# A change to a kernel

A Trainium2 kernel in raw Bass. Each change is traced through the code before it is run; then its result is given, and at the end why.

## The inputs

From the reference program:

~~~python
D_MODEL = 1024
BATCH = 1
SEQ = 512
DEPTH = 2
CHUNK = 64
RMS_EPS = 1e-6
S5_WIDTH = 512
S5_GROUP_CH = 16
S5_GROUPS = S5_WIDTH // S5_GROUP_CH
S5_STATE = 64
ML_HEADS = 4
ML_HEAD_DIM = 128
ML_WIDTH = ML_HEADS * ML_HEAD_DIM
ML_CONV = 4
AB_IN = S5_WIDTH + 3 * ML_WIDTH
AB_OUT = S5_WIDTH + ML_WIDTH
SWA_Q_HEADS = 16
SWA_KV_HEADS = 2
SWA_GROUP = SWA_Q_HEADS // SWA_KV_HEADS
SWA_HEAD_DIM = 64
SWA_WINDOW = 128
SWA_WIN_CHUNKS = SWA_WINDOW // CHUNK
SWA_QKV = (SWA_Q_HEADS + 2 * SWA_KV_HEADS) * SWA_HEAD_DIM
N_REL_BUCKETS = 32
REL_MAX_DIST = 128
D_FF = 2816
FFN_CONV = 3
N_EVEN = (DEPTH + 1) // 2
N_ODD = DEPTH // 2
kernel_name = 'hybrid_s5_mlstm_swa_convffn'
~~~

The reference program's inputs, by name, type and shape:

~~~text
x: float32 [1, 512, 1024]
rel_bias: float32 [32, 16]
norm_mix_g: float32 [2, 1024]
norm_ffn_g: float32 [2, 1024]
norm_final_g: float32 [1024]
ffn_w_up: float32 [2, 1024, 5632]
ffn_conv_w: float32 [2, 3, 2816]
ffn_conv_b: float32 [2, 2816]
ffn_w_down: float32 [2, 2816, 1024]
ab_w_in: float32 [1, 1024, 2048]
s5_log_dt: float32 [1, 32]
s5_a_re: float32 [1, 32, 64]
s5_a_im: float32 [1, 32, 64]
s5_b_re: float32 [1, 32, 64, 16]
s5_b_im: float32 [1, 32, 64, 16]
s5_c_re: float32 [1, 32, 16, 64]
s5_c_im: float32 [1, 32, 16, 64]
s5_d: float32 [1, 512]
s5_w_glu: float32 [1, 512, 512]
ml_conv_w: float32 [1, 4, 512]
ml_conv_b: float32 [1, 512]
ml_w_q: float32 [1, 4, 128, 128]
ml_w_k: float32 [1, 4, 128, 128]
ml_w_gates: float32 [1, 1536, 8]
ml_b_gates: float32 [1, 8]
ml_norm_g: float32 [1, 512]
ab_w_out: float32 [1, 1024, 1024]
swa_w_qkv: float32 [1, 1024, 1280]
swa_b_qkv: float32 [1, 1280]
swa_sinks: float32 [1, 16]
swa_w_o: float32 [1, 1024, 1024]
~~~

## The kernel

This version passes the check below. Parts that the changes do not touch are left out, as marked.

~~~python
from contextlib import ExitStack
import numpy as np
import concourse.bass as bass
from concourse import mybir
P = 128
SEQ = 512
DM = 1024
KB = DM // P
D_FF = 2816
FJ = D_FF // P
HEADS = 4
SB = SEQ // P
GROUPS, GCH, STATE = 32, 16, 64
PAIRS = GROUPS // 2
CH = P // GCH
NCH = SEQ // CH
SUP = 8
HALF_CH = NCH // 2
# ... lines 19 to 44 left out
RAWS, RING = 2, 4
# ... lines 46 to 69 left out
class Steps:
    def __init__(self, sem):
        self.sem, self.n, self.i, self.per = sem, 0, None, 0
    def up(self, ins):
        ins.then_inc(self.sem, 1)
        self.n += 1
# ... lines 76 to 82 left out
def build(nc, wstream, xT, params, bc, consts, band, outT, u_scratch):
# ... lines 84 to 86 left out
    def sem(name):
        return ctx.enter_context(nc.semaphore(name))
    top = [nc.sbuf_base + (-nc.sbuf_base) % 64]
    def at(name, shape, offset, dt=f32):
        return nc.alloc_sbuf_tensor_at(name, shape, dt, offset=offset)
# ... lines 92 to 97 left out
    raw = sb("raw", [P, RAWS, 8 * P])
    whi = sb("whi", [P, RING, 8 * P], f32r)
# ... lines 100 to 104 left out
    ident, later = con[:, 0, :], con[:, 1, :]
# ... lines 106 to 111 left out
    sum_hi, sum_lo = (at(n, [P, SEQ], sq_at + k, f32r) for n, k in (("sum_hi", 0), ("sum_lo", 2048)))
    ssum_at = top[0]
# ... lines 114 to 119 left out
    def cols(name, parts=P):
        o, n = COLS[name]
        return prm[0:parts, o:o + n]
    base = top[0]
    end = nc.sbuf_usable_end
    def plan(*items, start=base):
        o, out = start, []
        for name, shape, dt in items:
            out.append(at(name, shape, o, dt))
            o += size(shape)
        assert o <= end, (items[0][0], o - end)
        return out
    h_at = end - size([P, KB, SEQ]) - (end - size([P, KB, SEQ])) % 64
    h = at("h", [P, KB, SEQ], h_at)
    ahi, alo, gpad, cbuf, sbuf, vbuf, abuf = plan(
# ... lines 135 to 137 left out
    F2 = [P, PAIRS, P]
    F4 = [P, 2, PAIRS, P]
    (ff, gg, qT, kT, uc, uperm, xchi, xclo, sigo, xs, ksb) = plan(
# ... lines 141 to 143 left out
        ("xs", [P, 2, PAIRS, NCH], f32), ("ksb", [P, GROUPS, GCH], f32))
# ... lines 145 to 149 left out
    toep = at("toep", [P, CH, GROUPS, GCH], gg_at)
    gtmp = at("gtmp", [P, 2, PAIRS, GCH], base)
    gsig = at("gsig", [P, 4, SEQ], base)
    xin = at("xin", [P, KB, SEQ], m1_at)
    m1re = at("m1re", F2, xc_at)
    m1im = at("m1im", F2, xc_at + 8192)
    ga = at("ga", [P, 4, SEQ], m1_at)
    ysb = at("ysb", [P, 2, CH, 8, GCH], m1_at + 8192)
    vT = at("vT", [P, HEADS, SEQ], v_at)
    hb = at("hb", [P, 2, SEQ], v_at)
    otok = at("otok", [P, 2, SB, P], v_at + 4096)
    vtok = at("vtok", [P, HEADS, SB, P + 1], xc_at)
    past_v = xc_at + size([P, HEADS, SB, P + 1])
    yaf = at("yaf", [P, 4, SEQ], xc_at)
    lfs = at("lf", [32 + HEADS, SEQ], past_v)
    f_rows = slice(32, 32 + HEADS)
    lf = lfs[f_rows, :]
    arow = at("arow", [HEADS, SEQ], xc_at + 8192 + 4096)
# ... lines 168 to 181 stand in the diff
    uprod = at("uprod", [P, 2, PAIRS, HALF_CH], gg_at + 4096)
    xr = at("xr", [P, 2, 2, PAIRS, HALF_CH], gg_at + 8192)
    kt = at("kt", [P, SEQ], tail + 4096)
    dmask = at("dmask", [P, SEQ], pt_at)
    skipb = at("skipb", [GCH, SEQ], ssum_at - 2048)
    rtmp = at("rtmp", [P, 2, 2, PAIRS, GCH], tail + 4096 + 2112)
    fre, fim = ff[:, 0, :, :], ff[:, 1, :, :]
    gre, gim = gg[:, 0, :, :], gg[:, 1, :, :]
    (aq, akd, avT, vwin, bandsb, sbuf2, pbuf, ptb, ohi, olo, st) = plan(
        ("aq", [P, 8, SEQ], f32), ("akd", [P, 2, WIN + SEQ], f32), ("avT", [P, WIN + SEQ], f32),
        ("vwin", [P, NC, P], f32), ("bandsb", [P, QH, P], f32), ("sbuf2", [P, 2, 4, KW], f32),
        ("pbuf", [P, 4, 4, KW], f32), ("ptb", [P, 2, SEQ], f32), ("ohi", [P, 8, SEQ], f32r),
        ("olo", [P, 8, SEQ], f32r), ("st", [P, 4, 3, 4], f32))
    assert base + 5 * 16384 + 4096 <= h_at
    outb = at("outb", [P, KB, SEQ], xn_at)
    bank = [ctx.enter_context(nc.psum_tensor(f"bank{b}", [P, SEQ], f32)) for b in range(8)]
    raw_in = [sem(f"raw_in{s}") for s in range(RAWS)]
    half_in = [sem(f"half_in{t}") for t in range(RING)]
    gain_in, half_hi, half_lo = sem("gain_in"), sem("half_hi"), sem("half_lo")
    hi_done, lo_done = sem("hi_done"), sem("lo_done")
    tile_used = sem("tile_used")
    out_freed = sem("out_freed")
    params_in, con_in, bc_in, band_in = sem("params_in"), sem("con_in"), sem("bc_in"), sem("band_in")
    x_in = [sem(f"x_in{k}") for k in range(KB)]
    consts_set = sem("consts_set")
    pads_set = sem("pads_set")
    sq_done, acc_done = sem("sq_done"), sem("acc_done")
# ... lines 209 to 226 left out
    absf_done, expf_done, lnf_done, rows_done, sum_rows, floor_cols = (sem(n) for n in (
        "absf_done", "expf_done", "lnf_done", "rows_done", "sum_rows", "floor_cols"))
# ... lines 229 to 239 left out
    g0_done, g_mid, q_done, q_evac, k_evac, f_done = (sem(n) for n in (
        "g0_done", "g_mid", "q_done", "q_evac", "k_evac", "f_done"))
    kt_copied, kt_ready = sem("kt_copied"), sem("kt_ready")
    c_negated, f_last = sem("c_negated"), sem("f_last")
# ... lines 244 to 250 stand in the diff
    kdup_in = sem("kdup_in")
    qkv_done, vwin_ready, vwin_copied = sem("qkv_done"), sem("vwin_ready"), sem("vwin_copied")
    asc_ready, asc_read, asc_done, aexp_done, anorm_done, apt_ready, apt_copied, ao_ready = (sem(n) for n in (
        "asc_ready", "asc_read", "asc_done", "aexp_done", "anorm_done", "apt_ready", "apt_copied", "ao_ready"))
# ... lines 255 to 274 left out
    def _(sp):
        pairs_of = wstream[0:T_END - 1].rearrange("(r s) p f -> r s p f", s=RAWS)
        sp.dma_start(prm[:, 0:NFIRST], params[:, 0:NFIRST]).then_inc(gain_in, 16)
        for k in range(KB):
            sp.dma_start(xin[:, k, :], xT[:, k, :]).then_inc(x_in[k], 16)
            if k < 4:
                part = slice(512 * (k % 2), 512 * (k % 2) + 512)
                sp.dma_start(raw[:, k // 2, part], wstream[k // 2][:, part]).then_inc(
                    raw_in[k // 2] if k % 2 else half_in[k // 2], 16)
            if k == 4:
                sp.dma_start(prm[:, NFIRST:NCOL], params[:, NFIRST:NCOL]).then_inc(params_in, 16)
        for t in (2, 3):
            for k in range(2):
                part = slice(512 * k, 512 * k + 512)
                if k:
                    sp.wait_ge(lo_done, t - 1)
                else:
                    sp.wait_ge(half_lo, t - 1)
                sp.dma_start(raw[:, t % RAWS, part], wstream[t][:, part]).then_inc(
                    raw_in[t % RAWS] if k else half_in[t], 16)
        sp.dma_start(con[:, :, :], consts).then_inc(con_in, 16)
        def load(t, s, need):
            sp.wait_ge(lo_done, need)
            sp.dma_start(raw[:, s, :], wstream[t]).then_inc(raw_in[s], 16)
        def loads(t0, t1):
            with sp.Fori(t0 // 2, t1 // 2) as r:
                need0, need1 = sp.snap(r * 2 - 1), sp.snap(r * 2)
                sp.wait_ge(lo_done, need0)
                sp.dma_start(raw[:, 0, :], pairs_of[r, 0]).then_inc(raw_in[0], 16)
                sp.wait_ge(lo_done, need1)
                sp.dma_start(raw[:, 1, :], pairs_of[r, 1]).then_inc(raw_in[1], 16)
        sp.dma_start(bcp[:, :, :], bc).then_inc(bc_in, 16)
        for t in range(4, 9):
            load(t, t % RAWS, t - 1)
# ... lines 309 to 351 left out
    def _(pool):
        steps = Steps(pool_step)
        G = nc.gpsimd
        def do(ins):
            steps.up(ins)
        def settle():
            pool.wait_ge(pool_step, steps.value())
        G.memset(ones[:, :], 1.0)
        G.memset(prm[:, NCOL:NCOL + 1], EPS)
        G.memset(mean_w, 1.0 / DM).then_inc(consts_set, 1)
        G.memset(xpad[:, 0:3], 0.0)
        G.memset(cdiag[:, :, :, :, :], 0.0)
        G.memset(xs[:, :, :, 0:1], 0.0).then_inc(pads_set, 1)
# ... lines 365 to 367 left out
        def add_square(n, m):
            pool.wait_ge(sq_done, n + 1)
            if m == 0:
                pool.wait_ge(mean_done, n // KB)
                G.tensor_copy(ssum[:, :], sq[:, m % 2, :]).then_inc(acc_done, 1)
            else:
                pool.wait_ge(acc_done, n)
                G.tensor_tensor(ssum[:, :], ssum[:, :], sq[:, m % 2, :], ALU.add).then_inc(acc_done, 1)
        pool.wait_ge(gain_in, 16)
# ... lines 377 to 400 left out
        G.tensor_tensor(den, Tt[:, 0, pole], Tt[:, 1, pole], ALU.add).then_inc(lam_sq, 1)
# ... lines 402 to 443 left out
        def wide(ap):
            return ap.unsqueeze(1).unsqueeze(3).to_broadcast([P, 2, PAIRS, GCH])
        def g_step(s, src, br, bi, last=None):
# ... lines 447 to 449 left out
            tt(gg[:, 0, :, s * GCH:(s + 1) * GCH], T5[:, 0], U5[:, 1], ALU.subtract)
            ins = G.tensor_tensor(gg[:, 1, :, s * GCH:(s + 1) * GCH], T5[:, 1], U5[:, 0], ALU.add)
            steps.up(ins) if last is None else ins.then_inc(last, 1)
# ... lines 453 to 456 left out
        Tq, Uq = (ptmp[:, k:k + 2, 0:8 * PAIRS].rearrange("p r (a b) -> p r a b", b=2 * PAIRS) for k in (0, 2))
        pool.wait_ge(g0_done, 1)
        settle()
        for n in (1, 2, 4):
            q_re, q_im = (qq[:, r, n - 1, :].unsqueeze(1).unsqueeze(1).to_broadcast([P, 2, n, 2 * PAIRS])
                          for r in range(2))
            tt(Tq[:, :, 0:n, :], qq[:, :, 0:n, :], q_re, ALU.mult)
            tt(Uq[:, :, 0:n, :], qq[:, :, 0:n, :], q_im, ALU.mult)
            settle()
            tt(qq[:, 0, n:2 * n, :], Tq[:, 0, 0:n, :], Uq[:, 1, 0:n, :], ALU.subtract)
            ins = G.tensor_tensor(qq[:, 1, n:2 * n, :], Tq[:, 1, 0:n, :], Uq[:, 0, 0:n, :], ALU.add)
            ins.then_inc(q_done, 1) if n == 4 else steps.up(ins)
# ... lines 469 to 472 left out
        for s in range(5, CH):
            g_step(s, gg[:, :, :, 0:GCH], qq[:, 0, s - 1, pole], qq[:, 1, s - 1, pole], g_built)
            pool.wait_ge(g_built, s - 4)
            settle()
        Z, Tz, Uz, radii = qq[:, :, CH - 1, turning], Tt[:, :, turning], Uu[:, :, turning], C[:, 0, turning]
# ... lines 478 to 483 left out
        tt(turn[:, :, :, 0], Z, both(Uz[:, 0, :]), ALU.mult)
        settle()
        tt(Tz, turn[:, :, :, 0], qq[:, :, CH - 1, pole], ALU.mult)
        settle()
        G.tensor_tensor(radii, Tz[:, 0, :], Tz[:, 1, :], ALU.add).then_inc(radius_done, 1)
        n = 1
        while n < HALF_CH:
            Tn, Un = (ptmp[:, k:k + 2, 0:n * PAIRS].rearrange("p r (a b) -> p r a b", b=n) for k in (0, 2))
            t_re, t_im = (turn[:, r:r + 1, :, n - 1:n].to_broadcast([P, 2, PAIRS, n]) for r in range(2))
            tt(Tn, turn[:, :, :, 0:n], t_re, ALU.mult)
            tt(Un, turn[:, :, :, 0:n], t_im, ALU.mult)
            settle()
            tt(turn[:, 0, :, n:2 * n], Tn[:, 0], Un[:, 1], ALU.subtract)
            tt(turn[:, 1, :, n:2 * n], Tn[:, 1], Un[:, 0], ALU.add)
# ... lines 498 to 501 left out
        tt(jump, turn[:, :, :, HALF_CH - 1], both(radii), ALU.mult)
        CC = bcp[:, 2:4, :].rearrange("p r (a b) -> p r a b", b=GCH)
# ... lines 504 to 506 left out
        for s in range(5, CH):
            tt(T5, CC, wide(qq[:, 0, s, pole]), ALU.mult)
            tt(U5, CC, wide(qq[:, 1, s, pole]), ALU.mult)
            settle()
            slot = slice(s * GCH, (s + 1) * GCH)
            tt(ff[:, 0, :, slot], T5[:, 0], U5[:, 1], ALU.add)
# ... lines 513 to 519 stand in the diff
                        cols("ddiag", GCH).unsqueeze(2).to_broadcast([GCH, GROUPS, GCH]),
                        ALU.mult).then_inc(skip_set, 1)
        def turned_by(dst, src, back, after_sum=0):
            tt(tprod[:, :, :, :], src, turn[:, 0:1, :, :].to_broadcast([P, 2, PAIRS, HALF_CH]), ALU.mult)
            if after_sum:
                pool.wait_ge(hms_added, after_sum)
            tt(uprod[:, :, :, :], src, turn[:, 1:2, :, :].to_broadcast([P, 2, PAIRS, HALF_CH]), ALU.mult)
            settle()
            tt(dst[:, 0], tprod[:, 0], uprod[:, 1], ALU.add if back else ALU.subtract)
            return G.tensor_tensor(dst[:, 1], tprod[:, 1], uprod[:, 0], ALU.subtract if back else ALU.add)
        part = [xs[:, :, :, HALF_CH * b:HALF_CH * (b + 1)] for b in range(2)]
# ... lines 531 to 533 left out
        for b in range(2):
            turned_by(xr[:, b], part[b], True).then_inc(turned, 1)
            pool.wait_ge(turned, b + 1)
            settle()
        end, head = xr[:, 0, :, :, HALF_CH - 1], xr[:, 1, :, :, 0]
        pool.wait_ge(turned_scan, 2)
        product(end, jump[:, 0, :], jump[:, 1, :], Tz, Uz)
        tt(Tz[:, 0, :], Tz[:, 0, :], Uz[:, 1, :], ALU.subtract)
        tt(Tz[:, 1, :], Tz[:, 1, :], Uz[:, 0, :], ALU.add)
        settle()
        G.tensor_tensor(head, head, Tz, ALU.add).then_inc(carry_done, 1)
        for b in range(2):
# ... lines 546 to 548 left out
            turned_by(part[b], xr[:, b], False, after_sum=b).then_inc(scan_done, 1)
            pool.wait_ge(scan_done, b + 1)
            settle()
        G.memset(toep[:, 6:8, :, :], 0.0).then_inc(toep_clear, 1)
        G.memset(toep[:, 0:4, :, :], 0.0).then_inc(toep_clear, 1)
        for hd in range(HEADS - 1):
            pool.wait_ge(ybhi_done, hd + 1)
            G.tensor_tensor(xlo[:, 4 + hd, :], hb[:, hd % 2, :], xhi[:, 4 + hd, :].bitcast(f32),
                            ALU.subtract).then_inc(yb_done, 1)
        sum_squares(1)
        sum_squares(2)
        for w in range(2 * NC):
            p4 = pbuf[:, w % 4, :, 0:KW - 1]
            pool.wait_ge(asum_inv, w + 1)
            G.tensor_tensor(p4, p4, st[:, w % 4, 2, :].unsqueeze(2).to_broadcast([P, 4, P]),
# ... lines 564 to 568 left out
    def _(act):
        steps = Steps(act_step)
        A = nc.scalar.activation
        def split_hi(t, i=0, per=0):
            act.wait_ge(raw_in[t % RAWS], i * (8 * per) + 16 * (t // RAWS + 1))
            if t >= RING:
                wait_tile_used(act, (t - RING, i, per) if per else t - RING)
            A(whi[:, t % RING, :], raw[:, t % RAWS, :], ACT.Copy).then_inc(hi_done, 1)
# ... lines 577 to 593 left out
        def row_sum_hi(n):
            act.wait_ge(acc_done, KB * (n + 1))
            A(sum_hi[:, :], ssum[:, :], ACT.Copy).then_inc(sum_high, 1)
# ... lines 597 to 607 left out
        act.preload_act_table_set("natural_log_exp_and_others")
        act.wait_ge(gain_in, 16)
        A(sm[:, 39, :], cols("ldt"), ACT.Exp).then_inc(dt_done, 1)
        for k in range(KB):
            act.wait_ge(x_in[k], 16)
# ... lines 613 to 619 stand in the diff
        split_hi(RING)
        row_factor(0)
        act.wait_ge(bc_in, 16)
        A(bcp[:, 3, :], bcp[:, 3, :], ACT.Copy, scale=-1.0).then_inc(c_negated, 1)
        for t in range(1, 10):
            split_hi(t + RING)
            if 5 <= t < 9:
# ... lines 627 to 630 left out
                A(xcf[:, :], bank[7][:, :], ACT.Silu).then_inc(xcf_done, 1)
                act.wait_ge(xcf_done, m + 1)
                A(xchi[:, m, :], xcf[:, :], ACT.Copy).then_inc(xchi_done, 1)
        act.wait_ge(c_negated, 1)
        act.wait_ge(pads_set, 1)
        for f in range(2):
            r = slice(STATE * f, STATE * f + STATE)
            A(cdiag[r, :, :, f, :], bcp[r, 2:4, :].rearrange("p r (j i) -> p r j i", i=GCH),
              ACT.Copy).then_inc(cdiag_set, 1)
        split_hi(T_QK + 2)
        for hd in range(HEADS):
            act.wait_ge(qk_ready, hd + 1)
            A(qT[:, hd, :], bank[QK_BANK[hd]][:, :], ACT.Copy).then_inc(q_evac, 1)
        split_hi(T_QK + 3)
        for hd in range(HEADS):
            act.wait_ge(qk_ready, HEADS + hd + 1)
            A(kT[:, hd, :], bank[QK_BANK[hd]][:, :], ACT.Copy).then_inc(k_evac, 1)
        split_hi(T_QK + RING)
        for b in range(8):
            act.wait_ge(m1_ready, b + 1)
            dst = (m1re if b < 4 else m1im)[:, 4 * (b % 4):4 * (b % 4) + 4, :]
            A(dst, bank[4 + b % 4][:, :].rearrange("p (j q) -> p j q", q=P), ACT.Copy).then_inc(m1_copied, 1)
        act.wait_ge(k_ready, 1)
        A(kt[:, :], bank[3][:, :], ACT.Copy).then_inc(kt_copied, 1)
        for r in range(2):
            act.wait_ge(s5in_ready, r + 1)
            for k in range(2):
                ins = A(xs[:, r, 8 * k:8 * k + 8, 1:NCH],
                        bank[4 + 2 * r + k][:, :].rearrange("p (j c) -> p j c", c=NCH)[:, :, 0:NCH - 1], ACT.Copy)
            ins.then_inc(s5in_copied, 1)
        for hd in range(HEADS):
            act.wait_ge(vtok_ready, hd + 1)
            if hd == HEADS - 1:
                A(vtok[:, :, :, P:P + 1], ones[:, 0:HEADS * SB].rearrange("p (h s o) -> p h s o", s=SB, o=1), ACT.Copy)
            A(vtok[:, hd, :, 0:P], bank[4 + hd][:, :].rearrange("p (s v) -> p s v", v=P),
              ACT.Copy).then_inc(vtok_copied, 1)
# ... lines 667 to 673 stand in the diff
        A(lf, lf, ACT.Ln, bias=1.0).then_inc(lnf_done, 1)
        act.wait_ge(min_done, 1)
        act.wait_ge(radius_done, 1)
        radius = bank[1][:, :].rearrange("p (j c) -> p j c", c=HALF_CH)
        A(radius[:, :, 0:1], ones[:, 0:1].unsqueeze(2).to_broadcast([P, PAIRS, 1]), ACT.Copy, scale=0.0)
        A(radius[:, :, 1:], sm[:, 23, :].unsqueeze(2).to_broadcast([P, PAIRS, HALF_CH - 1]),
          ACT.Copy).then_inc(radius_set, 1)
        split_hi(T_O + RING)
        split_hi(T_O + 1 + RING)
        def decay(hd, s):
            act.wait_ge(nmb_ready, hd + 1)
            act.wait_ge(masked, hd + 1)
            if hd:
                act.wait_ge(w_done, SB * (hd - 1) + s + 1)
            ins = A(ebuf[:, E_AT[s]:E_AT[s] + P], dmask[:, P * s:P * s + P], ACT.Exp, bias=acol[:, s, hd:hd + 1])
            if s < SB - 1:
                ins = A(ebuf[:, E_AT[s] + P:E_AT[s] + E_WIDTH[s]], bank[2][:, P * (s + 1):], ACT.Exp,
                        bias=acol[:, s, hd:hd + 1])
            ins.then_inc(e_done, 1)
        def head_squares(hd):
            act.wait_ge(w_used, SB * (hd + 1))
            for k in range(2):
                ins = A(hsm[:, hd % 2, 0, 2 * k:2 * k + 2], tokens(hd, k)[:, :, P], ACT.Square, scale=EPS ** 0.5)
# ... lines 697 to 699 left out
            for t in range(SB):
                ins = A(otok[:, hd % 2, t, :], tokens(hd, t // 2)[:, t % 2, 0:P], ACT.Square, scale=float(P) ** -0.5,
                        accum_out=hsm[:, hd % 2, 1, t:t + 1])
            ins.then_inc(hsq_done, 1)
        def head_factor(hd):
            act.wait_ge(hms_added, hd + 1)
            steps.up(A(hsm[:, hd % 2, 2, :], hsm[:, hd % 2, 2, :], ACT.Ln))
            act.wait_ge(act_step, steps.value())
            A(hsm[:, hd % 2, 2, :], hsm[:, hd % 2, 2, :], ACT.Exp, scale=-0.5).then_inc(hfac_done, 1)
        def head_hi(hd):
            act.wait_ge(head_gated, hd + 1)
            A(xhi[:, 4 + hd, :], hb[:, hd % 2, :], ACT.Copy).then_inc(ybhi_done, 1)
        def s5_output(q):
            act.wait_ge(y_ready, q + 1)
            for f in range(2):
                first = 4 * (q % 2) + 2 * f
                A(ysb[:, q // 2, :, first:first + 2, :].rearrange("p t j i -> p j t i"),
                  bank[Y_BANK[q % 2] + f][:, 0:2 * P].rearrange("p (j t i) -> p j t i", t=CH, i=GCH),
                  ACT.Copy).then_inc(y_copied, 1)
        def s5_gelu(half):
# ... lines 720 to 725 left out
            for m in (2 * half, 2 * half + 1):
                A(xhi[:, m, :], ga[:, m, :], ACT.Copy).then_inc(gahi_done, 1)
        act.wait_ge(acol_copied, 1)
        for s in range(SB):
# ... lines 730 to 735 left out
        A(floor[:, :, :], bank[3][:, 0:SB * HEADS].rearrange("p (s h) -> p s h", h=HEADS), ACT.Exp,
          scale=-2.0).then_inc(floor_set, 1)
        for hd in range(HEADS):
# ... lines 739 to 767 left out
        def gated_hi(m):
            act.wait_ge(out_freed, O_GLU + m + 1)
            A(xhi[:, m, :], yaf[:, m, :], ACT.Copy).then_inc(yahi_done, 1)
# ... lines 771 to 779 left out
        def fresh_hi(g, m):
            A(xhi[:, m, :], h[:, m, :], ACT.Copy, scale=col(g, m)).then_inc(xhi_done, 1)
# ... lines 782 to 804 left out
        def mlp(l):
            t0, d0 = T_UP[l], T_DN[l]
            with act.Fori(0, FJ // 2) as i:
                for jj in range(2):
# ... lines 809 to 814 left out
                    A(ahi[:, i * 2 + jj, :], abuf[:, :], ACT.Copy).then_inc(ahi_done, 1)
            n = 1 + 2 * l + 1
            def down(i, last):
                for s in range(12):
# ... lines 819 to 822 left out
                    if ends:
                        act.wait_ge(out_freed, i * 4 + (O_DN[l] + m + 1))
                        square(h[:, i * 4 + m, :], KB * n + m, m % 2, i, 4)
                        if l == 0:
                            o = COLS["g_mix1"][0] + m
                            A(xhi[:, i * 4 + m, :], h[:, i * 4 + m, :], ACT.Copy,
# ... lines 829 to 849 left out
        def item_probs(v):
# ... lines 851 to 853 left out
            A(ptb[:, v % 2, :], bank[6][:, :], ACT.Copy).then_inc(apt_copied, 1)
        def item_hi(v):
            act.wait_ge(ao_ready, v + 1)
            A(ohi[:, v // 2, 256 * (v % 2):256 * (v % 2) + 256], bank[7][:, 0:256], ACT.Copy).then_inc(ohi_done, 1)
        for m in range(3):
            split_hi(T_QKV + m + RING)
            if m == 1:
                for b in range(2):
                    act.wait_ge(vwin_ready, b + 1)
                    A(vwin[:, 4 * b:4 * b + 4, :], bank[4 + b][:, :].rearrange("p (c v) -> p c v", v=P),
                      ACT.Copy).then_inc(vwin_copied, 1)
# ... lines 865 to 878 left out
    def _(dve):
        steps = Steps(dve_step)
        V = nc.vector
        def settle():
            dve.wait_ge(dve_step, steps.value())
        def split_lo(t, i=0, per=0):
            dve.wait_ge(hi_done, i * per + (t + 1))
            V.tensor_tensor(wlo[:, t % RING, :], raw[:, t % RAWS, :], whi[:, t % RING, :].bitcast(f32),
                            ALU.subtract).then_inc(lo_done, 1)
        def operand_lo(src, g, k, m):
            dve.wait_ge(xhi_done, KB * k + m + 1)
            V.scalar_tensor_tensor(out=xlo[:, m, :], in0=src[:, m, :], scalar=col(g, m),
                                   in1=xhi[:, m, :].bitcast(f32), op0=ALU.mult,
                                   op1=ALU.subtract).then_inc(xlo_done, 1)
# ... lines 893 to 898 stand in the diff
            dve.wait_ge(xhi_done, k + 1)
            V.scalar_tensor_tensor(out=xlo[:, k, :], in0=xin[:, k, :], scalar=col("g_mix0", k),
                                   in1=xhi[:, k, :].bitcast(f32), op0=ALU.mult,
                                   op1=ALU.subtract).then_inc(xlo_done, 1)
            t, part = k // 2, slice(512 * (k % 2), 512 * (k % 2) + 512)
            dve.wait_ge(hi_done if k % 2 else half_hi, t + 1)
            V.tensor_tensor(wlo[:, t, part], raw[:, t % RAWS, part], whi[:, t, part].bitcast(f32),
                            ALU.subtract).then_inc(lo_done if k % 2 else half_lo, 1)
        dve.wait_ge(params_in, 16)
        for m in range(KB):
            dve.wait_ge(sq_done, m + 1)
            if m:
                dve.wait_ge(acc_done, m)
                V.tensor_tensor(ssum[:, :], ssum[:, :], sq[:, m % 2, :], ALU.add).then_inc(acc_done, 1)
# ... lines 913 to 918 left out
        V.reciprocal(sm[:, 26, :], sm[:, 26, :]).then_inc(s5_recip, 1)
# ... lines 920 to 922 left out
        def wide(ap):
            return ap.unsqueeze(1).unsqueeze(3).to_broadcast([P, 2, PAIRS, GCH])
        t5, u5 = gtmp, bank[5][:, :].rearrange("p (r j i) -> p r j i", r=2, i=GCH)
        qp = bank[4][:, 0:2 * SUP * PAIRS].rearrange("p (r k j) -> p r k j", r=2, j=PAIRS)
        def g_step(s):
            steps.up(V.tensor_tensor(t5[:, :, :, :], gg[:, :, :, 0:GCH], wide(qp[:, 0, s - 1, :]), ALU.mult))
            steps.up(V.tensor_tensor(u5, gg[:, :, :, 0:GCH], wide(qp[:, 1, s - 1, :]), ALU.mult))
            settle()
            part = slice(s * GCH, (s + 1) * GCH)
            steps.up(V.tensor_tensor(gg[:, 0, :, part], t5[:, 0], u5[:, 1], ALU.subtract))
            V.tensor_tensor(gg[:, 1, :, part], t5[:, 1], u5[:, 0], ALU.add).then_inc(g_mid, 1)
            settle()
            dve.wait_ge(g_mid, s)
        c2 = bcp[:, 2:4, :].rearrange("p r (j i) -> p r j i", i=GCH)
# ... lines 937 to 944 left out
        qr = bank[2][:, 0:2 * SUP * PAIRS].rearrange("p (r k j) -> p r k j", r=2, j=PAIRS)
        ur = bank[1][:, :].rearrange("p (r j i) -> p r j i", r=2, i=GCH)
        def read_out(s):
            steps.up(V.tensor_tensor(rtmp[:, 0], c2, wide(qr[:, 0, s, :]), ALU.mult))
            steps.up(V.tensor_tensor(ur, c2, wide(qr[:, 1, s, :]), ALU.mult))
            settle()
            part = slice(s * GCH, (s + 1) * GCH)
            steps.up(V.tensor_tensor(ff[:, 0, :, part], rtmp[:, 0, 0], ur[:, 1], ALU.add))
            V.tensor_tensor(ff[:, 1, :, part], rtmp[:, 0, 1], ur[:, 0], ALU.subtract).then_inc(f_done, 1)
# ... lines 954 to 958 left out
        def conv_lo(m):
            dve.wait_ge(xchi_done, m + 1)
            V.tensor_tensor(xclo[:, m, :], xcf[:, :], xchi[:, m, :].bitcast(f32),
                            ALU.subtract).then_inc(xclo_done, 1)
        for t in range(12):
# ... lines 964 to 973 left out
            elif t < 8:
                if m:
                    dve.wait_ge(mconv_done, m)
                V.tensor_tensor(xpad[:, 3:], src[:, :], rstd[:, :], ALU.mult).then_inc(out_freed, 1)
# ... lines 978 to 984 left out
                steps.up(V.tensor_scalar(acc, xpad[:, 3:], col("mlw", 4 * m + 3), col("mlb", m), ALU.mult, ALU.add))
                for w in (2, 1, 0):
                    settle()
                    ins = V.scalar_tensor_tensor(out=acc, in0=xpad[:, w:w + SEQ], scalar=col("mlw", 4 * m + w),
                                                 in1=acc, op0=ALU.mult, op1=ALU.add)
                    if w:
                        steps.up(ins)
# ... lines 992 to 1006 left out
        steps.up(V.tensor_copy(qp, qq[:, :, :, 0:PAIRS]))
# ... lines 1008 to 1014 left out
        steps.up(V.tensor_copy(qr, qq[:, :, :, 0:PAIRS]))
# ... lines 1016 to 1023 left out
        split_lo(T_QK + RING)
        dve.wait_ge(kt_ready, 1)
        k_rows = bank[6][:, :].rearrange("p (g i) -> p g i", i=GCH)
        V.tensor_copy(ksb[:, :, :], k_rows).then_inc(k_copied, 1)
        dve.wait_ge(k_copied, 1)
# ... lines 1029 to 1035 stand in the diff
        V.scalar_tensor_tensor(out=lf_p, in0=bank[0][f_rows, :], scalar=0.0, in1=lf,
                               op0=ALU.min, op1=ALU.subtract).then_inc(min_done, 1)
        dve.wait_ge(min_done, 1)
        steps.up(V.tensor_tensor_scan(fcum[:, :], ones[f_rows, 0:1].to_broadcast([HEADS, SEQ]), lf_p, 0.0,
                                      ALU.mult, ALU.add))
        out_gate(1)
        settle()
        dve.wait_ge(fsel_ready, 1)
        steps.up(V.tensor_tensor(a_p, bank[0][0:HEADS, :], fcum[:, :], ALU.subtract))
        settle()
        V.tensor_copy(arow[:, :], a_p).then_inc(arow_done, 1)
# ... lines 1047 to 1056 stand in the diff
        dve.wait_ge(acol_ready, 1)
        V.tensor_copy(acol[:, :, :], bank[5][:, 0:SB * HEADS].rearrange("p (s h) -> p s h", h=HEADS)
                      ).then_inc(acol_copied, 1)
        def weights(k):
            hd, s = k // SB, k % SB
# ... lines 1062 to 1068 left out
        def mask_decay(hd):
            dve.wait_ge(nmb_ready, hd + 1)
            V.tensor_tensor(dmask[:, :].rearrange("p (s k) -> p s k", k=P),
                            bank[2][:, :].rearrange("p (s k) -> p s k", k=P),
                            later.unsqueeze(1).to_broadcast([P, SB, P]), ALU.add).then_inc(masked, 1)
        def head_floor(hd):
            dve.wait_ge(floor_set, 1)
            dve.wait_ge(dsq_done, hd + 1)
            V.scalar_tensor_tensor(out=hsm[:, hd % 2, 0, :], in0=floor[:, :, hd], scalar=EPS, in1=hsm[:, hd % 2, 0, :],
                                   op0=ALU.mult, op1=ALU.max).then_inc(floored, 1)
        def head_sum(hd):
            dve.wait_ge(floored, hd + 1)
            dve.wait_ge(hsq_done, hd + 1)
            V.tensor_tensor(hsm[:, hd % 2, 2, :], hsm[:, hd % 2, 0, :], hsm[:, hd % 2, 1, :],
                            ALU.add).then_inc(hms_added, 1)
        def head_scale(hd):
            dve.wait_ge(hfac_done, hd + 1)
            for k in range(2):
                ins = V.tensor_tensor(otok[:, hd % 2, 2 * k:2 * k + 2, :], tokens(hd, k)[:, :, 0:P],
                                      hsm[:, hd % 2, 2, 2 * k:2 * k + 2].unsqueeze(2).to_broadcast([P, 2, P]), ALU.mult)
# ... lines 1089 to 1096 left out
        def head_lo(hd):
            dve.wait_ge(ybhi_done, hd + 1)
            V.tensor_tensor(xlo[:, 4 + hd, :], hb[:, hd % 2, :], xhi[:, 4 + hd, :].bitcast(f32),
                            ALU.subtract).then_inc(yb_done, 1)
# ... lines 1101 to 1112 left out
        weights(SB)
        for hd in range(1, HEADS):
            weights(SB * hd + 1)
            head_floor(hd - 1)
            head_sum(hd - 1)
            weights(SB * hd + 2)
# ... lines 1119 to 1121 left out
            weights(SB * hd + 3)
            if hd + 1 < HEADS:
                weights(SB * (hd + 1))
# ... lines 1125 to 1135 left out
        for m in range(4):
            dve.wait_ge(gahi_done, m + 1)
            V.tensor_tensor(xlo[:, m, :], ga[:, m, :], xhi[:, m, :].bitcast(f32),
                            ALU.subtract).then_inc(galo_done, 1)
        def gated_lo(m):
            dve.wait_ge(yahi_done, m + 1)
            V.tensor_tensor(xlo[:, m, :], yaf[:, m, :], xhi[:, m, :].bitcast(f32),
                            ALU.subtract).then_inc(ya_done, 1)
# ... lines 1144 to 1186 left out
        def mlp(l):
            t0, d0, fw = T_UP[l], T_DN[l], "fw%d" % l
            V.memset(gpad[:, 0:2], 0.0)
            with dve.Fori(0, FJ // 2) as i:
                steps.enter(i, 4)
                for jj in range(2):
# ... lines 1193 to 1218 left out
                    V.tensor_tensor(alo[:, i * 2 + jj, :], abuf[:, :], ahi[:, i * 2 + jj, :].bitcast(f32),
                                    ALU.subtract).then_inc(alo_done, 1)
# ... lines 1221 to 1224 left out
            def down(i, last):
                for s in range(8 if last else 12):
                    wait_tile_used(dve, (d0 + s, i, 12))
                    if s % 3 == 2 and not (last and s == 11):
# ... lines 1229 to 1233 left out
                        if l == 0:
# ... lines 1235 to 1237 left out
                            V.scalar_tensor_tensor(
                                out=xlo[:, i * 4 + m, :], in0=h[:, i * 4 + m, :],
                                scalar=prm[:, bass.ds(i * 4 + o, 1)], in1=xhi[:, i * 4 + m, :].bitcast(f32),
                                op0=ALU.mult, op1=ALU.subtract).then_inc(xlo_done, 1)
# ... lines 1242 to 1282 left out
        def scores(w):
            pair, part = w // 2, w % 2
# ... lines 1285 to 1310 left out
        def item_lo(v):
            part = slice(256 * (v % 2), 256 * (v % 2) + 256)
            dve.wait_ge(ohi_done, v + 1)
            V.tensor_tensor(olo[:, v // 2, part], bank[7][:, 0:256], ohi[:, v // 2, part].bitcast(f32),
                            ALU.subtract).then_inc(olo_done, 1)
# ... lines 1316 to 1338 left out
        def scale_half(hf, m0, m1):
            out = outb[:, m0:m1, HALF[hf]]
            V.tensor_tensor(out, out, rstd[:, HALF[hf]].unsqueeze(1).to_broadcast([P, m1 - m0, SEQ // 2]),
# ... lines 1342 to 1359 left out
    def _(pe):
        MM = nc.tensor.matmul
        def block3(dst, slot, b, rhi, rlo, start, stop):
            wh, wl = whi[:, slot, b * P:(b + 1) * P], wlo[:, slot, b * P:(b + 1) * P]
            MM(dst, wh, rhi, start=start, stop=False)
            MM(dst, wh, rlo, start=False, stop=False)
            return MM(dst, wl, rhi, start=False, stop=stop)
# ... lines 1367 to 1377 left out
        def mean(n):
            pe.wait_ge(sum_split, n + 1)
            MM(bank[7][:, :], mean_r[:, :], sum_hi[:, :], start=True, stop=False)
            MM(bank[7][:, :], mean_r[:, :], sum_lo[:, :], start=False, stop=True).then_inc(mean_done, 1)
        def transpose(dst, src, k):
            return nc.tensor.transpose(dst, src, ident[0:k, 0:k])
        pe.wait_ge(consts_set, 1)
        for _ in range(10):
            MM(bank[6][:, 0:P], ones[:, :], ones[:, :], start=True, stop=True)
        for t in range(RING):
            for b in (2 * t, 2 * t + 1):
                def column(w, m):
                    return w[:, t, (4 * (b % 2) + m) * P:(4 * (b % 2) + m + 1) * P]
                pe.wait_ge(xhi_done, b + 1)
                pe.wait_ge(hi_done if b % 2 else half_hi, t + 1)
                for m in range(4):
                    MM(bank[m][:, :], column(whi, m), xhi[:, b, :], start=b == 0, stop=False)
                pe.wait_ge(xlo_done, b + 1)
                for m in range(4):
                    MM(bank[m][:, :], column(whi, m), xlo[:, b, :], start=False, stop=False)
                pe.wait_ge(lo_done if b % 2 else half_lo, t + 1)
                for m in range(4):
                    ins = MM(bank[m][:, :], column(wlo, m), xhi[:, b, :], start=False, stop=b == KB - 1)
# ... lines 1401 to 1439 left out
        for k in range(12):
            q = k % 4
            ins = MM(bank[0][32 * q:32 * q + 8, :], cols("wg")[:, 8 * k:8 * k + 8],
# ... lines 1443 to 1447 left out
        for jb in range(4):
            for r, g in enumerate((gre, gim)):
                for q in range(4):
                    j = 4 * jb + q
                    ins = MM(bank[3][32 * q:32 * q + 32, jb * P:(jb + 1) * P],
# ... lines 1453 to 1457 left out
        for r, m1 in enumerate((m1re, m1im)):
            for g in range(GROUPS):
                p0, j = STATE * (g % 2), g // 2
                ins = MM(bank[4 + 2 * r + j // 8][p0:p0 + STATE, (j % 8) * NCH:(j % 8 + 1) * NCH],
                         m1[:, j, p0:p0 + STATE], uc[:, g, :], start=True, stop=True)
            ins.then_inc(s5in_ready, 1)
        for hd in range(HEADS):
            pe.wait_ge(s5in_copied, 1 + hd // 2)
            for s in range(SB):
# ... lines 1467 to 1471 left out
        MM(bank[0][0:32 + HEADS, :], cols("selg", 104), g8[:, :], start=True, stop=True).then_inc(fsel_ready, 1)
# ... lines 1473 to 1479 left out
        pe.wait_ge(arow_done, 1)
        for s in range(SB):
            ins = transpose(bank[5][:, s * HEADS:(s + 1) * HEADS], arow[:, s * P:(s + 1) * P], HEADS)
        ins.then_inc(acol_ready, 1)
# ... lines 1484 to 1492 stand in the diff
            if k >= 2:
                pe.wait_ge(w_done, k - 1)
            MM(bank[4 + k % 2][:, 0:SEQ - P * s], kT[:, hd, s * P:(s + 1) * P], qT[:, hd, s * P:],
               start=True, stop=True).then_inc(sc_ready, 1)
        def turn_output(hd):
# ... lines 1498 to 1500 left out
            for t in range(SB):
                ins = transpose(bank[3][:, P * t:P * t + P], otok[:, hd % 2, t, :], P)
            ins.then_inc(o_turned, 1)
        def s5_output(q):
# ... lines 1505 to 1508 left out
            for jj in range(2):
                for f in range(2):
                    for cg in range(2):
                        g = 2 * (4 * q + 2 * jj + cg) + f
                        MM(y(f, cg, jj), uc[:, g, :], toep[:, :, g, :], start=jj == 0, stop=False)
            for jj in range(2):
                for r in range(2):
                    for f in range(2):
                        for cg in range(2):
                            j, k = 4 * q + 2 * jj + cg, slice(STATE * f, STATE * f + STATE)
                            ins = MM(y(f, cg, jj), xs[k, r, j, 0:NCH], ff[k, r, j, :], start=False,
# ... lines 1520 to 1531 left out
        pe.wait_ge(rows_done, 1)
# ... lines 1533 to 1540 left out
        for s in range(SB):
            ins = transpose(bank[3][:, s * HEADS:(s + 1) * HEADS], fcum[:, s * P:(s + 1) * P], HEADS)
        ins.then_inc(floor_cols, 1)
        for hd in range(HEADS):
            for s in range(SB):
                k = SB * hd + s
# ... lines 1547 to 1551 left out
                for t in range(s, SB):
                    ins = MM(tokens(hd, t // 2)[:, t % 2, :], wbuf[:, k % 2, P * (t - s):P * (t - s) + P],
                             vtok[:, hd, s, :], start=s == 0 and t % 2 == 0, stop=s == t and t % 2 == 1)
                ins.then_inc(w_used, 1)
                if k + 2 < SB * HEADS:
# ... lines 1557 to 1682 left out
        def item_scores(w):
            pair, part = w // 2, w % 2
# ... lines 1685 to 1705 left out
        def item_out(v):
            pair, part = v // 2, v % 2
# ... lines 1708 to 1770 left out
def kernel(**inputs):
# ... lines 1772 to 1788 left out
    def mlp(l):
        up = _tiles(a["ffn_w_up"][l])
# ... lines 1791 to 1793 left out
        for w in _tiles(a["ffn_w_down"][l]):
            for k0, k1 in ((0, 8), (8, 15), (15, FJ)):
                part = w[:, k0 * P:k1 * P]
# ... lines 1797 to 1831 left out
    selg = np.zeros((P, 32 + HEADS), f32)
# ... lines 1833 to 1857 left out
~~~

## The check

Each version is built for the chip and then run in the instruction-level simulator with its race detector on. The run must end, and the outputs must be finite and agree with the reference within bounds. A version can fail by a data race, a semaphore race, a deadlock, NaN or inf, wrong values, a read of memory that it has not written, or a refusal by the build. The simulator fills memory that was never written with NaN and refuses most reads of bytes that still belong to an earlier tile.

## Change 1, to the kernel above

~~~diff
--- before.py
+++ after.py
@@ -168,14 +168,14 @@
     fcum = at("fcum", [HEADS, SEQ], xc_at + 8192 + 6144)
     wbuf = at("wbuf", [P, 2, SEQ], past_v)
     cdiag = at("cdiag", [P, 2, PAIRS, 2, GCH], sigo_at + 4096)
-    nm = at("nm", [32 + HEADS, SEQ], ssum_at - 4096, f32r)
+    nmrow = at("nmrow", [HEADS, SEQ], ssum_at - 4096)
     g8 = at("g8", [104, SEQ], ssum_at)
     tail = sigo_at + 8192 + size([P, 2, PAIRS, NCH]) + 2048
-    bcp, xpad, cacc, xcf, ptmp, sm, qq, acol, turn, floor, hsm, selr = plan(
+    bcp, xpad, cacc, xcf, ptmp, sm, qq, acol, turn, floor, hsm = plan(
         ("bcp", [P, 4, PAIRS * GCH], f32), ("xpad", [P, 3 + SEQ], f32), ("cacc", [P, SEQ], f32),
         ("xcf", [P, SEQ], f32), ("ptmp", [P, 4, 256], f32), ("sm", [P, 40, PAIRS], f32),
         ("qq", [P, 2, SUP, 2 * PAIRS], f32), ("acol", [P, SB, HEADS], f32),
-        ("turn", [P, 2, PAIRS, HALF_CH], f32), ("floor", [P, SB, HEADS], f32), ("hsm", [P, 2, 3, SB], f32), ("selr", [P, HEADS], f32r), start=tail)
+        ("turn", [P, 2, PAIRS, HALF_CH], f32), ("floor", [P, SB, HEADS], f32), ("hsm", [P, 2, 3, SB], f32), start=tail)
     pt_at = tail + 4096 + 2112 + 2 * 2048
     ebuf = at("ebuf", [P, sum(E_WIDTH)], tail + 4096)
     tprod = at("tprod", [P, 2, PAIRS, HALF_CH], gg_at)
@@ -244,7 +244,6 @@
     sum_high, sum_split = sem("sum_high"), sem("sum_split")
     masked = sem("masked")
     radius_done, radius_set, min_done = sem("radius_done"), sem("radius_set"), sem("min_done")
-    nm_clear, sel_set = sem("nm_clear"), sem("sel_set")
     arow_done, toep_mid = sem("arow_done"), sem("toep_mid")
     turned, turned_scan, carry_done, skip_set = (sem(n) for n in (
         "turned", "turned_scan", "carry_done", "skip_set"))
@@ -513,7 +512,6 @@
             G.tensor_tensor(ff[:, 1, :, slot], T5[:, 1], U5[:, 0], ALU.subtract).then_inc(f_last, 1)
             pool.wait_ge(f_last, s - 4)
             settle()
-        G.memset(nm[:, :].bitcast(f32), 0.0).then_inc(nm_clear, 1)
         pool.wait_ge(params_in, 16)
         G.tensor_tensor(skipb[:, :].rearrange("p (g i) -> p g i", i=GCH),
                         ident[0:GCH, 0:GCH].unsqueeze(1).to_broadcast([GCH, GROUPS, GCH]),
@@ -613,7 +611,8 @@
             A(xhi[:, k, :], xin[:, k, :], ACT.Copy, scale=col("g_mix0", k)).then_inc(xhi_done, 1)
             t, part = k // 2, slice(512 * (k % 2), 512 * (k % 2) + 512)
             act.wait_ge(raw_in[t % RAWS] if k % 2 else half_in[t], 16 * (t // RAWS + 1) if k % 2 else 16)
-            A(whi[:, t, part], raw[:, t % RAWS, part], ACT.Copy).then_inc(hi_done if k % 2 else half_hi, 1)
+            if k:
+                A(whi[:, t, part], raw[:, t % RAWS, part], ACT.Copy).then_inc(hi_done if k % 2 else half_hi, 1)
         for m in range(KB):
             square(xin[:, m, :], m, m % 2)
         row_sum_hi(0)
@@ -667,7 +666,6 @@
         act.preload_act_table_set("natural_log_exp_and_others")
         act.wait_ge(fsel_ready, 1)
         A(lf, bank[0][f_rows, :], ACT.Abs).then_inc(absf_done, 1)
-        A(selr[0:32 + HEADS, :], cols("selg", 32 + HEADS)[:, 0:HEADS], ACT.Copy).then_inc(sel_set, 1)
         act.wait_ge(absf_done, 1)
         A(lf, lf, ACT.Exp, scale=-1.0).then_inc(expf_done, 1)
         act.wait_ge(expf_done, 1)
@@ -893,6 +891,8 @@
         def row_sum_lo(n):
             dve.wait_ge(sum_high, n + 1)
             V.tensor_tensor(sum_lo[:, :], ssum[:, :], sum_hi[:, :].bitcast(f32), ALU.subtract).then_inc(sum_split, 1)
+        dve.wait_ge(half_in[0], 16)
+        V.tensor_copy(whi[:, 0, 0:512], raw[:, 0, 0:512]).then_inc(half_hi, 1)
         dve.wait_ge(gain_in, 16)
         for k in range(KB):
             dve.wait_ge(x_in[k], 16)
@@ -1029,7 +1029,6 @@
         dve.wait_ge(skip_set, 1)
         V.tensor_tensor(ksb[0:GCH, :, :], k_rows[0:GCH], skipb[:, :].rearrange("p (g i) -> p g i", i=GCH),
                         ALU.add).then_inc(k_final, 1)
-        dve.wait_ge(nm_clear, 1)
         dve.wait_ge(lnf_done, 1)
         dve.wait_ge(vtok_copied, HEADS)
         lf_p, a_p, peak = bank[7][f_rows, :], bank[7][0:HEADS, :], bank[6][0:HEADS, :]
@@ -1047,10 +1046,7 @@
         dve.wait_ge(arow_done, 1)
         steps.up(V.tensor_tensor_scan(peak, arow[:, :], a_p, 0.0, ALU.max, ALU.max))
         settle()
-        steps.up(V.tensor_scalar(nm[0:HEADS, :], peak, -1.0, None, ALU.mult))
-        settle()
-        V.scalar_tensor_tensor(out=nm[f_rows, :], in0=peak, scalar=-1.0, in1=nm[0:HEADS, :].bitcast(f32),
-                               op0=ALU.mult, op1=ALU.subtract).then_inc(rows_done, 1)
+        V.tensor_scalar(nmrow[:, :], peak, -1.0, None, ALU.mult).then_inc(rows_done, 1)
         V.tensor_tensor(fcum[:, :], peak, fcum[:, :], ALU.add).then_inc(sum_rows, 1)
         turned_half(0)
         turned_half(1)
@@ -1484,9 +1480,7 @@
         def broadcast_max(hd):
             if hd:
                 pe.wait_ge(e_done, SB * hd)
-            else:
-                pe.wait_ge(sel_set, 1)
-            MM(bank[2][:, :], selr[0:32 + HEADS, hd:hd + 1].to_broadcast([32 + HEADS, P]), nm[:, :],
+            MM(bank[2][:, :], ident[0:HEADS, hd:hd + 1].to_broadcast([HEADS, P]), nmrow[:, :],
                start=True, stop=True).then_inc(nmb_ready, 1)
         def head_scores(k):
             hd, s = k // SB, k % SB
~~~

### Trace

1. The hunks in order.
   - Tensors: `nm` (36 rows, f32r, at `ssum_at - 4096`) becomes `nmrow` (4 rows, f32, same offset). `selr` leaves the end of the plan.
   - Semaphores `nm_clear` and `sel_set` go.
   - Pool: the memset of `nm` goes.
   - ACT, first loop: the copy into `whi[:, 0, 0:512]` at k = 0 goes, with its `half_hi` increment.
   - ACT: the `selr` copy goes.
   - DVE: a new `tensor_copy` of `raw[:, 0, 0:512]` into `whi[:, 0, 0:512]` increments `half_hi`.
   - DVE: the `nm_clear` wait goes, and `nmrow` gets one `tensor_scalar` in place of two instructions.
   - PE: `broadcast_max` multiplies an `ident` column by `nmrow` into bank 2, without the `sel_set` wait.

2. Space and address of `nmrow`. It spans 2048 bytes per partition, as `nm` did, and ends where `skipb` starts (`ssum_at - 2048`). `selr` was last in its plan, so no other offset moves. No overlap appears that was not there before.

3. Values of the new broadcast. The stationary operand is `ident[0:4, hd:hd+1]` broadcast to [4, 128], and the moving one is `nmrow` [4, 512]. The Trainium skill's page "TensorE: Matmul & The Clock Gate" gives the result as `lhsT.T @ rhs`. For hd = 0 every output row is row 0 of `nmrow`, and for hd = 3 it is row 3, which is -peak of the head. The output has 512 fp32 columns, one bank. The rows of `ident` from 0 to 3 are non-zero only on the diagonal, so no unwritten row enters: K is 4 and all four rows are written. Both operands start at partition 0. The old high and low parts are not needed with plain fp32 operands. The values hold.

4. Does the single DVE write have its input ready? The scan into `peak` (bank 6) goes through `steps.up`, then `settle()`, then `V.tensor_scalar(nmrow[:, :], peak, -1.0, None, ALU.mult).then_inc(rows_done, 1)`. The following `fcum` add only reads `peak` and does not touch `nmrow`. `pe.wait_ge(rows_done, 1)` still stands on PE before the head work. This closes.

5. Did the removed waits order anything else? On Pool, `skip_set` comes after the old memset, and DVE still waits for `skip_set`. `sel_set` came on ACT before the Ln that raises `lnf_done`. DVE waits for `lnf_done` before its rows work, so `rows_done` already implies that part of ACT's queue. Earlier DVE uses of bank 2 (`qr`) feed `read_out`, whose products are settled before later DVE work. The `selg` columns are still used for `fsel_ready` with 104 columns. These removals close.

6. The moved weight copy: operand and first read. DVE waits `half_in[0] >= 16`, the completion of the DMA of `raw[:, 0, 0:512]`, then writes fp32 into an f32r tile. DVE already writes f32r tiles such as `wlo` and `sum_lo`, and SBUF to SBUF is open to VectorE. Without the ACT copy, DVE is the only writer of `whi[:, 0, 0:512]` for t = 0. Its consumers are DVE at k = 0 (`dve.wait_ge(half_hi, 1)`) and PE at b = 0 (`pe.wait_ge(half_hi, 1)`).

7. Who increments `half_hi` now? DVE raises it once for t = 0. ACT raises it at k = 2, 4, 6 for t = 1, 2, 3. The total is still 4, so no wait starves. Before the change ACT made all four in its own queue order. The question is whether a threshold of 1 can now be reached by ACT's k = 2 increment.

8. ACT run by hand.
   - k = 0: waits `gain_in`, `x_in[0]`, writes `xhi[:, 0]`, waits `half_in[0] >= 16`, and `if k:` skips the copy.
   - k = 1: waits `x_in[1]` and `raw_in[0] >= 16`, copies `whi[:, 0, 512:1024]`, raises `hi_done`.
   - k = 2: waits `x_in[2]` and `half_in[1] >= 16`, copies `whi[:, 1, 0:512]`, raises `half_hi`.
   None of these waits is on anything DVE raises. The loop prints whole, so no hidden wait stands between.

9. Could SP order it indirectly? SP issues the loads for k = 0 to 3 with no `half_lo` or `lo_done` wait; they fill raw slots 0 and 1. The first SP wait that depends on DVE is `sp.wait_ge(half_lo, t - 1)` with t = 2, which guards `half_in[2]` and so ACT only from k = 4 on. That load needs `half_lo >= 1`, hence DVE's t = 0 subtraction, so the increments for t = 2 and t = 3 come later. The one for t = 1 has no such guard.

10. Consequence. `half_hi` goes 0 to 1 either by DVE's copy or by ACT's copy of t = 1, with nothing ordering the two. The skill's page "Trainium Architecture — The Big Picture" says that the engines have their own instruction streams and synchronize only through semaphores. Shared waiting on `half_in[0]` gives both a common start, not an order between DVE's completion and ACT's third iteration. If ACT's comes first, PE at b = 0 passes `half_hi >= 1` with `whi[:, 0, 0:512]` unwritten. DVE's own wait can be met by the wrong increment as well; the DVE page denies that program order alone makes a read-after-write safe.

11. Would timing hide it? In a usual run DVE's copy starts as soon as the first weight half lands, and ACT's k = 2 comes after several DMAs and ACT instructions, so the values may come out right. The ambiguity does not depend on timing: two unordered increments from different engines meet the same wait. At b = 2 the threshold is 2 and needs both, since the t = 2 increment is behind DVE's t = 0 work, so that wait is sound. The fault lies at threshold 1.

12. Weighing. The `nmrow` rewrite holds in value, space and order. The moved copy makes `half_hi` a semaphore with two unordered incrementers, and the waits for 1 on PE and DVE can be met by either. A data race on `whi[:, 0, 0:512]` follows from the same cause but is the consequence; the detector should name the semaphore first. The forecast is a semaphore race on `half_hi`.

Verdict before the run: it fails with a semaphore race (chance of passing: 5 in 100).

### Result

The version failed with a semaphore race.

~~~text
SemaphoreRace: Activation (I-769) increments semaphore 107:half_hi from 1 to 2 and is not ordered after DVE (I-1897)'s wait for it >= 1, which can be met by DVE (I-1891) (incremented it to 1) and also by this update: on hardware the wait may pass after either.
~~~

## Trying a fix

Step 10 found this fault: I-1891 is DVE's copy for t = 0, I-769 likely ACT's for t = 1, I-1897 DVE's wait at k = 0. ACT's first `half_hi` increment must follow DVE's; one wait on ACT covers PE's wait too and keeps the copy on DVE.

~~~diff
--- before.py
+++ after.py
@@ -612,4 +612,6 @@
             t, part = k // 2, slice(512 * (k % 2), 512 * (k % 2) + 512)
             act.wait_ge(raw_in[t % RAWS] if k % 2 else half_in[t], 16 * (t // RAWS + 1) if k % 2 else 16)
+            if k == 2:
+                act.wait_ge(half_hi, 1)
             if k:
                 A(whi[:, t, part], raw[:, t % RAWS, part], ACT.Copy).then_inc(hi_done if k % 2 else half_hi, 1)
~~~

ACT's increment from 1 to 2 now follows the DVE increment that every wait for 1 counts, so it is safe. ACT makes the later ones in queue order, and the total stays 4. DVE's copy waits only for `half_in[0]`, whose load SP issues unconditionally, so no cycle arises. No space changes. The remaining risk is a fault in the `nmrow` rewrite that the first stop hid, such as an ordering once given by `nm_clear` or `sel_set`; the printed waits make this unlikely. Chance of passing: 88 in 100.

The patched version passed the check.

The run confirms that the wait on ACT cures the race in the simulator; the patched version was not run on a chip. `whi[:, 0, 0:512]` is now complete before the first ACT increment. What is given up is the overlap of ACT's t = 1 first-half copy with DVE's copy. The count stays shared. The `nmrow` rewrite passed as part of the whole, and no run tested it alone.

## Why change 1 failed

An increment that a wait did not count is safe when it is ordered after that wait or after the increments that the wait counted; that point is settled from the tools' source. Before the change, ACT's queue order gave the second. A chip could be harmed (not run): PE could read the tile half unwritten, though in the simulated order DVE's increment came first, so the harm depends on timing.

The trace in hindsight. The forecast was right. Steps 8 to 10 decided it: ACT run by hand, the unguarded first loads, and the wait for 1 open to either engine. Step 5's claim on bank 2 (`qr`) agrees with the printed `read_out`, which has a `settle()` after the products, but the calls are in left-out lines. Step 5 is false in one detail: in `cols("selg", 104)` the 104 is the `parts` argument, so it selects 104 partitions, not 104 columns. That does not touch the verdict. Step 11's threshold 2 claim recounts correctly: the t = 2 load needs `half_lo >= 1`. The failing result leaves the `nmrow` rewrite open by itself, but the patched version keeps it and passes.

To carry over. When one of several increments of a counting semaphore moves to another engine, check for each wait that every increment it does not count, moved or left behind, is ordered after that wait or after the increments that it counts.
